# A change to a kernel

A Trainium2 kernel in Tile. Each change is traced through the code before it is run; then its result is given, and at the end why.

## The reference

~~~python
import jax, jax.numpy as jnp
from jax import lax
import numpy as np
D_MODEL = 1024
BATCH = 1
SEQ = 2048
DEPTH = 2
HEAD_DIM = 64
N_HEADS_A = D_MODEL // HEAD_DIM
WIDTH_A = N_HEADS_A * HEAD_DIM
N_Q_HEADS_B = D_MODEL // HEAD_DIM
N_KV_HEADS_B = 4
GROUP_B = N_Q_HEADS_B // N_KV_HEADS_B
WIDTH_B = N_Q_HEADS_B * HEAD_DIM
KV_WIDTH_B = N_KV_HEADS_B * HEAD_DIM
WINDOW = 128
Q_BLOCK = 128
ROT_DIM = HEAD_DIM // 4
ROPE_THETA = 500000.0
EPS = 1e-6
N_A_LAYERS = DEPTH // 2
N_B_LAYERS = DEPTH - N_A_LAYERS
kernel_name = "yoco_fox_swa_sink_hybrid"
def rmsnorm(x, g):
    xf = x.astype(jnp.float32)
    y = xf * lax.rsqrt(jnp.mean(xf * xf, axis=-1, keepdims=True) + EPS)
    return (y * g.astype(jnp.float32)).astype(x.dtype)
def partial_rope(x, positions):
    x_rot, x_pass = x[..., :ROT_DIM], x[..., ROT_DIM:]
    half = ROT_DIM // 2
    inv_freq = jnp.power(jnp.float32(ROPE_THETA), -jnp.arange(0, ROT_DIM, 2, dtype=jnp.float32) / ROT_DIM)
    ang = positions.astype(jnp.float32)[:, None] * inv_freq[None, :]
    cos = jnp.cos(ang)[None, :, None, :]
    sin = jnp.sin(ang)[None, :, None, :]
    xr = x_rot.astype(jnp.float32)
    x1, x2 = xr[..., :half], xr[..., half:]
    rot = jnp.concatenate([x1 * cos - x2 * sin, x1 * sin + x2 * cos], axis=-1)
    return jnp.concatenate([rot.astype(x.dtype), x_pass], axis=-1)
def fox_attention(q, k, v, log_f):
    b, s, h, d = q.shape
    nb = s // Q_BLOCK
    scale = HEAD_DIM ** -0.5
    c = jnp.cumsum(log_f, axis=1)
    c_k = jnp.transpose(c, (0, 2, 1))
    q_blocks = jnp.moveaxis(q.reshape(b, nb, Q_BLOCK, h, d), 1, 0)
    c_blocks = jnp.moveaxis(c_k.reshape(b, h, nb, Q_BLOCK), 2, 0)
    k_pos = jnp.arange(s)
    def block(args):
        idx, qi, ci = args
        logits = jnp.einsum('bqhd,bkhd->bhqk', qi, k, preferred_element_type=jnp.float32) * scale
        logits = logits + ci[..., :, None] - c_k[..., None, :]
        q_pos = idx * Q_BLOCK + jnp.arange(Q_BLOCK)
        causal = k_pos[None, :] <= q_pos[:, None]
        logits = jnp.where(causal, logits, -jnp.inf)
        p = jax.nn.softmax(logits, axis=-1)
        return jnp.einsum('bhqk,bkhd->bqhd', p.astype(v.dtype), v)
    out = lax.map(block, (jnp.arange(nb), q_blocks, c_blocks))
    return jnp.moveaxis(out, 0, 1).reshape(b, s, h, d)
def swa_sink_attention(q, k, v, sinks):
    b, s, hq, d = q.shape
    hkv = k.shape[2]
    g = hq // hkv
    nb = s // WINDOW
    scale = HEAD_DIM ** -0.5
    qb = q.reshape(b, nb, WINDOW, hkv, g, d)
    pad = ((0, 0), (WINDOW, 0), (0, 0), (0, 0))
    kb = jnp.pad(k, pad).reshape(b, nb + 1, WINDOW, hkv, d)
    vb = jnp.pad(v, pad).reshape(b, nb + 1, WINDOW, hkv, d)
    k_band = jnp.concatenate([kb[:, :-1], kb[:, 1:]], axis=2)
    v_band = jnp.concatenate([vb[:, :-1], vb[:, 1:]], axis=2)
    logits = jnp.einsum('bnqhgd,bnkhd->bnhgqk', qb, k_band, preferred_element_type=jnp.float32) * scale
    diff = (jnp.arange(WINDOW)[:, None] + WINDOW) - jnp.arange(2 * WINDOW)[None, :]
    in_window = (diff >= 0) & (diff < WINDOW)
    k_abs = jnp.arange(nb)[:, None] * WINDOW + jnp.arange(2 * WINDOW)[None, :] - WINDOW
    valid = in_window[None] & (k_abs >= 0)[:, None, :]
    logits = jnp.where(valid[None, :, None, None], logits, -jnp.inf)
    sink = jnp.broadcast_to(sinks.astype(jnp.float32).reshape(1, 1, hkv, g, 1, 1), logits.shape[:-1] + (1,))
    probs = jax.nn.softmax(jnp.concatenate([logits, sink], axis=-1), axis=-1)[..., :-1]
    out = jnp.einsum('bnhgqk,bnkhd->bnqhgd', probs.astype(v.dtype), v_band)
    return out.reshape(b, s, hq, d)
def setup_inputs(seed: int = 0) -> dict:
    key = jax.random.key(seed)
    ks = jax.random.split(key, 20)
    f32 = jnp.float32
    in_a = 3 * WIDTH_A + N_HEADS_A + WIDTH_A
    in_b = WIDTH_B + WIDTH_B
    return {
        "x": jax.random.normal(ks[0], (BATCH, SEQ, D_MODEL), f32),
        "positions": jnp.arange(SEQ, dtype=jnp.int32),
        "norm_a_g": 1.0 + 0.02 * jax.random.normal(ks[1], (N_A_LAYERS, D_MODEL), f32),
        "w_in_a": jax.random.normal(ks[2], (N_A_LAYERS, D_MODEL, in_a), f32) * D_MODEL ** -0.5,
        "b_forget": 3.0 + 0.1 * jax.random.normal(ks[3], (N_A_LAYERS, N_HEADS_A), f32),
        "qnorm_a_g": 1.0 + 0.02 * jax.random.normal(ks[4], (N_A_LAYERS, HEAD_DIM), f32),
        "knorm_a_g": 1.0 + 0.02 * jax.random.normal(ks[5], (N_A_LAYERS, HEAD_DIM), f32),
        "w_out_a": jax.random.normal(ks[6], (N_A_LAYERS, WIDTH_A, D_MODEL), f32) * WIDTH_A ** -0.5,
        "kv_norm_g": 1.0 + 0.02 * jax.random.normal(ks[7], (D_MODEL,), f32),
        "w_kv": jax.random.normal(ks[8], (D_MODEL, 2 * KV_WIDTH_B), f32) * D_MODEL ** -0.5,
        "knorm_b_g": 1.0 + 0.02 * jax.random.normal(ks[9], (HEAD_DIM,), f32),
        "norm_b_g": 1.0 + 0.02 * jax.random.normal(ks[10], (N_B_LAYERS, D_MODEL), f32),
        "w_in_b": jax.random.normal(ks[11], (N_B_LAYERS, D_MODEL, in_b), f32) * D_MODEL ** -0.5,
        "qnorm_b_g": 1.0 + 0.02 * jax.random.normal(ks[12], (N_B_LAYERS, HEAD_DIM), f32),
        "sinks": 0.5 * jax.random.normal(ks[13], (N_B_LAYERS, N_Q_HEADS_B), f32),
        "w_out_b": jax.random.normal(ks[14], (N_B_LAYERS, WIDTH_B, D_MODEL), f32) * WIDTH_B ** -0.5,
    }
def reference(x, positions, norm_a_g, w_in_a, b_forget, qnorm_a_g, knorm_a_g, w_out_a,
              kv_norm_g, w_kv, knorm_b_g, norm_b_g, w_in_b, qnorm_b_g, sinks, w_out_b):
    b, s, _ = x.shape
    h = x
    k_shared = None
    v_shared = None
    for layer in range(DEPTH):
        if layer < N_A_LAYERS:
            i = layer
            u = rmsnorm(h, norm_a_g[i])
            proj = u @ w_in_a[i]
            q, k, v, f_logit, gate = jnp.split(
                proj, [WIDTH_A, 2 * WIDTH_A, 3 * WIDTH_A, 3 * WIDTH_A + N_HEADS_A], axis=-1)
            q = rmsnorm(q.reshape(b, s, N_HEADS_A, HEAD_DIM), qnorm_a_g[i])
            k = rmsnorm(k.reshape(b, s, N_HEADS_A, HEAD_DIM), knorm_a_g[i])
            v = v.reshape(b, s, N_HEADS_A, HEAD_DIM)
            log_f = jax.nn.log_sigmoid((f_logit + b_forget[i]).astype(jnp.float32))
            o = fox_attention(q, k, v, log_f).reshape(b, s, WIDTH_A)
            h = h + (o * jax.nn.silu(gate)) @ w_out_a[i]
        else:
            if layer == N_A_LAYERS:
                u_kv = rmsnorm(h, kv_norm_g)
                k_s, v_s = jnp.split(u_kv @ w_kv, [KV_WIDTH_B], axis=-1)
                k_shared = partial_rope(rmsnorm(k_s.reshape(b, s, N_KV_HEADS_B, HEAD_DIM), knorm_b_g), positions)
                v_shared = v_s.reshape(b, s, N_KV_HEADS_B, HEAD_DIM)
            j = layer - N_A_LAYERS
            u = rmsnorm(h, norm_b_g[j])
            q, gate = jnp.split(u @ w_in_b[j], [WIDTH_B], axis=-1)
            q = partial_rope(rmsnorm(q.reshape(b, s, N_Q_HEADS_B, HEAD_DIM), qnorm_b_g[j]), positions)
            o = swa_sink_attention(q, k_shared, v_shared, sinks[j]).reshape(b, s, WIDTH_B)
            h = h + (o * jax.nn.silu(gate)) @ w_out_b[j]
    return h
_drawn_inputs = setup_inputs
def setup_inputs(seed=0):
    import zlib
    import numpy as np
    out = dict(_drawn_inputs(seed))
    spreads = {}
    factors = {'norm_a_g': 8.0,
     'b_forget': 4.541,
     'qnorm_a_g': 8.0,
     'knorm_a_g': 8.0,
     'kv_norm_g': 8.0,
     'knorm_b_g': 8.0,
     'norm_b_g': 8.0,
     'qnorm_b_g': 8.0,
     'sinks': 200.0}
    for name, (base, spread) in spreads.items():
        noise = np.random.default_rng([zlib.crc32(name.encode()), seed]).standard_normal(out[name].shape)
        drawn = base * np.exp(spread * noise) if base else spread * noise
        out[name] = __import__('jax').numpy.asarray(drawn.astype(out[name].dtype))
    for name, factor in factors.items():
        out[name] = (out[name] * factor).astype(out[name].dtype)
    return out
~~~

## The kernel

This version passes the check below. Parts that the changes do not touch are left out, as marked.

~~~python
import math
from contextlib import ExitStack
from functools import partial
from itertools import cycle
import numpy as np
import concourse.bass as bass
import concourse.tile as tile
from concourse import mybir
from concourse._compat import with_exitstack
F32 = mybir.dt.float32
F32R = mybir.dt.float32r
BF16 = mybir.dt.bfloat16
I16 = mybir.dt.int16
I32 = mybir.dt.int32
AF = mybir.ActivationFunctionType
ALU = mybir.AluOpType
AX = mybir.AxisListType
PSUM = bass.MemoryType.PSUM
DRAM = bass.MemoryType.DRAM
P = 128
S = 2048
D = 1024
NTB = S // P
NDT = D // P
H = 16
HD = 64
NKV = 4
G = H // NKV
CH = 512
NCH = S // CH
EPS = 1e-6
NEG = -1e30
ROT = 16
THETA = 500000.0
V_LAG = 3
AHEAD = 13
SUM_LAG = 5
LOAD_AT = 7
PREP_AT = (284, 298)
RAW_AT = 302
KEPT = 2 * 3 * NDT
PAIRS_LOADED = 5
PAIRS_READY = 2
KV_LOAD_AT = 1
KV_SPLIT_AT = 3
NORM_AHEAD = 2
LOADED_AHEAD = 3
QK_LAG = 1
FACTOR_AT = 7
ROW_AT = 2
JOBS_AT = (0, 3, 6, 9)
MAX_AT = 5
EARLY = 24
REST_AT = 3
VECTORS_AT = 8
ANGLES_AT = 11
FORGET_AT = (1, 5, 8, 9, 10, 11)
T_LAG_B = 3
V_LAG_B = 4
O_LAG_B = 8
B_AHEAD = 8
B_LOAD_AT = 6
B_SPLIT_AT = 4
FEED_1 = 0
FEED_2 = 6
SLOTS = dict(big=8, st=4, wr=2, wh=9, wl=9, sq=2, qn=2, rows=1, rot=1, ro1=1, ro2=2)
BANKS = dict(b2=3, pa=1, pb=1)
BANKS_B = dict(b2=2, fl=1, pa=2, pb=1)
BANKS_ATT = dict(sc=3, mx=1, pa=1, pb=1, ac=1)
def r_(ap):
    return ap.bitcast(F32R)
def f_(ap):
    return ap.bitcast(F32)
class Pairs:
    def __init__(self, trunk, w):
        self.t, self.w = trunk, w
        self.tiles, self.raws, self.W, self.Y = {}, {}, {}, {}
        self.loaded = self.ready = 0
    def load(self, s, tags=("wh", "wl", "wh", "wl")):
        self.tiles[s] = [self.t.sb(tag, [P, CH]) for tag in tags]
        self.t.gated_load(s // NDT, s % NDT, self.tiles[s])
        self.loaded = s + 1
    def prepare(self, s):
        if s % 4 == 0:
            self.Y[s // 4] = self.t.sb("big", [P, 4, 2, CH], F32R)
        self.t.gated(self.y(s), self.tiles.pop(s))
        self.ready = s + 1
    def y(self, s):
        return self.Y[s // 4][:, s % 4]
    def weight_load(self, p, to=None):
        self.raws[p] = self.t.sb("st", [P, D]) if to is None else to
        self.t.nc.sync.dma_start(out=self.raws[p], in_=self.w[p * P : (p + 1) * P, :])
    def weight_split(self, p):
        nc = self.t.nc
        if p % 2 == 0:
            both = self.t.sb("big", [P, 2, 2, D], F32R)
            self.W[p], self.W[p + 1] = both[:, 0], both[:, 1]
        h, lo = (self.W[p][:, k] for k in range(2))
        raw = self.raws.pop(p)
        nc.scalar.copy(h, raw)
        nc.vector.tensor_tensor(lo, raw, f_(h), ALU.subtract)
    def step(self, s):
        while self.loaded < min(s + PAIRS_LOADED + 1, NCH * NDT):
            self.load(self.loaded)
        if self.ready < min(s + PAIRS_READY + 1, NCH * NDT):
            self.prepare(self.ready)
        if s + PAIRS_READY < NDT:
            self.weight_split(s + PAIRS_READY)
        if s + NDT // 2 < NDT:
            self.weight_load(s + NDT // 2)
class Trunk:
    def __init__(self, ctx, tc, a, out):
        self.ctx, self.tc, self.nc, self.a, self.out = ctx, tc, tc.nc, a, out
        dr = ctx.enter_context(tc.tile_pool(name="dram", bufs=1, space=DRAM))
        self.d = {
            name: dr.tile(shape, F32, name=name, tag=name)
# ... lines 117 to 135 left out
        self.const = ctx.enter_context(tc.tile_pool(name="const", bufs=1))
        self.mem = ctx.enter_context(tc.tile_pool(name="mem", bufs=1))
# ... lines 138 to 140 left out
    def sb(self, tag, shape, dt=F32, bufs=None):
        return self.mem.tile(shape, dt, name=tag, tag=tag, bufs=bufs or SLOTS[tag])
    def psum(self, banks):
        if self.acc_open is not None:
            self.acc_open.__exit__(None, None, None)
            self.acc_open = None
        if banks is not None:
            self.banks = banks
            self.acc_open = self.tc.tile_pool(
                name="acc", bufs=1, space=PSUM, reuse_waits="tile"
            )
            self.acc = self.acc_open.__enter__()
    def ps(self, tag, shape):
        return self.acc.tile(shape, F32, name=tag, tag=tag, bufs=self.banks[tag])
    def constants(self):
        nc, cp, a = self.nc, self.const, self.a
        def select(view, src, pattern, base, cm, fill):
            nc.gpsimd.affine_select(
                out=view, in_=src, pattern=pattern, compare_op=ALU.is_ge,
                fill=fill, base=base, channel_multiplier=cm,
            )
        def tile_(name, shape, dt=F32):
            return cp.tile(shape, dt, name=name, tag=name)
        self.ones = tile_("ones", [P, P])
        nc.gpsimd.memset(self.ones, 1.0)
        self.tri = tile_("tri", [P, P])
        select(self.tri, self.ones, [[1, P]], 0, -1, 0.0)
        self.ident = tile_("ident", [P, P])
        select(self.ident, self.tri, [[-1, P]], 0, 1, 0.0)
        self.fold = tile_("fold", [P, 32])
        nc.vector.tensor_tensor(self.fold, self.ident[:, :32], self.ident[:, 32:64], ALU.add)
        for c in (64, 96):
            nc.vector.tensor_tensor(self.fold, self.fold, self.ident[:, c : c + 32], ALU.add)
        nc.vector.tensor_single_scalar(self.fold, self.fold, 2.0, ALU.mult)
        self.identb = tile_("identb", [P, P], BF16)
        nc.vector.tensor_copy(self.identb, self.ident)
        self.mask_s = tile_("mask_s", [P, 2, P], BF16)
        nc.gpsimd.memset(self.mask_s, 0.0)
        for i in range(2):
            select(self.mask_s[:, i], self.mask_s[:, i], [[1, P]], 0, -1, NEG)
        self.band = tile_("band", [P, 2, P], BF16)
        nc.gpsimd.memset(self.band[:, 0], 0.0)
        select(self.band[:, 0, :], self.band[:, 0, :], [[-1, P]], 0, 1, NEG)
        nc.vector.tensor_tensor(self.band[:, 1], self.tri, self.ident, ALU.subtract)
        self.loads = []
        warm = tile_("warm", [P, 1])
        nc.scalar.activation(warm, self.ones[:, :1], AF.Sqrt)
        def vector(name, n, views):
            t = tile_(name, [P, n])
            for rows, src in views:
                self.loads.append((t[rows], src))
            return t
        def column(name, src, n):
            return vector(name, n, [(slice(0, P), src.rearrange("(t p) -> p t", p=P))])
        def pair_column(name, src):
            col = src.rearrange("(p o) -> p o", o=1)
            return vector(name, 1, [(slice(0, HD), col), (slice(HD, P), col)])
        def row(name, src, n):
            return vector(name, n, [(slice(0, P), src.to_broadcast([P, n]))])
        self.g_a = column("g_a", a["norm_a_g"][0], NDT)
        self.bf = row("bf", a["b_forget"], H)
# ... lines 202 to 209 left out
    def load_vectors(self, loads):
        for t, src in loads:
            self.tc.keep_in_program_order(
                self.nc.sync.dma_start(out=t, in_=src, allow_slow_non_contiguous=True)
            )
    def vectors(self):
        nc = self.nc
        self.load_vectors(self.loads[1:])
        for t in (self.g_qb, self.g_kb):
            for s in range(2):
                nc.vector.memset(t[s * HD : s * HD + ROT, :], 1.0)
        nc.vector.tensor_single_scalar(self.g_qb, self.g_qb, HD**-0.5, ALU.mult)
    def angles(self):
        nc, a = self.nc, self.a
        sh = [P, NTB, 8]
        pi = self.sb("sq", [P, NTB], I32)
        self.tc.keep_in_program_order(
            nc.sync.dma_start(
# ... lines 228 to 230 left out
        )
        pf = self.sb("qn", [P, NTB])
        nc.vector.tensor_copy(pf, pi)
        inv = np.power(
# ... lines 235 to 240 left out
        nc.vector.tensor_scalar(
            k, ang, float(np.float32(1.0 / (2.0 * math.pi))), magic, ALU.mult, ALU.add
        )
        nc.vector.tensor_single_scalar(k, k, magic, ALU.subtract)
        c1 = 6.28125
        c2 = float(np.float32(round((2 * math.pi - c1) * 2.0**20) / 2.0**20))
        c3 = float(np.float32(2 * math.pi - c1 - c2))
        for c in (c1, c2, c3):
            nc.vector.scalar_tensor_tensor(ang, k, -c, ang, ALU.mult, ALU.add)
        cst = self.const.tile([P, 2, NTB, 8], F32, name="cossin", tag="cossin")
        cs, sn = cst[:, 0], cst[:, 1]
        lim = 3.1415925
        nc.vector.tensor_scalar(sn, ang, lim, -lim, ALU.min, ALU.max)
        nc.vector.tensor_single_scalar(cs, sn, -1.0, ALU.mult)
        nc.vector.tensor_tensor(cs, cs, sn, ALU.max)
        nc.vector.tensor_scalar(cs, cs, -1.0, float(np.float32(math.pi / 2)), ALU.mult, ALU.add)
        nc.scalar.activation(cst, cst, AF.Sin)
        self.cs, self.sn = cs, sn
    def rotary(self, g):
        nc = self.nc
        t = self.sb("rot", [P, 2, NTB, ROT])
        C, T = t[:, 0], t[:, 1]
        def gb(lo):
            return g[:, lo : lo + 8].unsqueeze(1).to_broadcast([P, NTB, 8])
        nc.vector.tensor_tensor(C[:, :, :8], self.cs, gb(0), ALU.mult)
        nc.vector.tensor_tensor(C[:, :, 8:], self.cs, gb(8), ALU.mult)
        nc.vector.scalar_tensor_tensor(T[:, :, :8], self.sn, -1.0, gb(8), ALU.mult, ALU.mult)
        nc.vector.tensor_tensor(T[:, :, 8:], self.sn, gb(0), ALU.mult)
        return C, T
    def flip(self, out, in_):
        return self.nc.tensor.transpose(out, in_, self.ident)
    def rstd(self, sm, n, count, ss=None, out=None):
        nc = self.nc
        ss_, v, r, t = (sm[:, i, :n] for i in range(4))
        ss = ss_ if ss is None else ss
        nc.vector.tensor_scalar(v, ss, 1.0 / count, EPS, ALU.mult, ALU.add)
        nc.scalar.activation(t, v, AF.Sqrt)
        nc.vector.reciprocal(r, t)
        nc.vector.tensor_tensor(t, r, r, ALU.mult)
        nc.vector.scalar_tensor_tensor(t, t, -0.5, v, ALU.mult, ALU.mult)
        out = r if out is None else out
        nc.vector.scalar_tensor_tensor(out, t, 1.5, r, ALU.add, ALU.mult)
        return out
    def load_block(self, src, tb):
        xt = self.sb("wr" if tb % 2 and tb < NTB - 4 else "st", [P, D])
        if len(src.shape) == 4:
            self.nc.sync.dma_start(out=xt.rearrange("p (c t) -> p c t", t=P), in_=src[tb])
        else:
            self.nc.sync.dma_start(out=xt, in_=src[tb * P : (tb + 1) * P, :])
        return xt
    def split_block(self, xt, turned, uh, ul):
        nc = self.nc
        if turned:
            u = xt.rearrange("p (c t) -> p c t", t=P)
        else:
            u = self.ps("b2", [P, NDT, P])
            for dt in range(NDT):
                self.flip(u[:, dt, :], xt[:, dt * P : (dt + 1) * P])
        nc.scalar.copy(uh, u)
        nc.vector.tensor_tensor(ul, u, f_(uh), ALU.subtract)
    def block_squares(self, xt):
        nc = self.nc
        nc.scalar.activation(xt, xt, AF.Square)
        sums = self.sb("ro2", [P, P])
        nc.vector.tensor_reduce(sums, xt.rearrange("p (c t) -> p t c", t=P), AX.X, ALU.add)
        return sums
    def block_sums(self, both, tb):
        nc = self.nc
        ps = self.ps("pa", [P, 2])
        for i, sums in enumerate(both):
            self.tc.keep_in_program_order(
                nc.tensor.matmul(
                    ps[:, i : i + 1], sums, self.ones[:, :1], start=True, stop=True
                )
            )
        return ps
    def rstd_row(self, r, i):
        nc = self.nc
        ps = self.ps("pa", [NTB, P])
        self.tc.keep_in_program_order(self.flip(ps, r))
        row = self.sb("ro1", [NTB, P])
        nc.vector.tensor_single_scalar(row, ps, 0.5 if i else 1.0, ALU.mult)
        nc.sync.dma_start(out=self.d["rr"][i].rearrange("(b t) -> b t", t=P), in_=row)
# ... lines 324 to 359 left out
    def weights_ahead(self, src, g, hs, ls):
        raws = {}
        for i in range(KV_SPLIT_AT - KV_LOAD_AT + NDT // 2):
# ... lines 363 to 376 left out
            yield
    def split_weight(self, h, lo, raw, gain):
        nc = self.nc
        return (
            nc.scalar.activation(h, raw, AF.Copy, scale=gain),
            nc.vector.scalar_tensor_tensor(lo, raw, gain, f_(h), ALU.mult, ALU.subtract),
        )
    def qk_norm(self, ps, nh, tb, rope, r0):
# ... lines 385 to 394 left out
        if rope is not None:
            C, T = rope
            t1, t2 = self.sb("ro1", [P, nh, ROT]), self.sb("ro2", [P, nh, ROT])
            def bc(tab, lo, n):
                return tab[:, tb, lo : lo + n].unsqueeze(1).to_broadcast([P, nh, n])
            nc.vector.tensor_tensor(t1, qn[:, :, :ROT], bc(C, 0, ROT), ALU.mult)
# ... lines 401 to 404 left out
    def qk_transpose(self, qn, nh, gain, stage, t0, tag):
        nc = self.nc
        np_ = nh // 2
        tps = self.ps(tag, [P, np_, P])
        qf = qn.rearrange("p h d -> p (h d)")
        for j in range(np_):
            self.flip(tps[:, j, :], qf[:, j * P : (j + 1) * P])
        hv, lv = (s[:, :, t0 : t0 + P] for s in stage)
        nc.scalar.activation(r_(hv), tps, AF.Copy, scale=gain)
        nc.vector.scalar_tensor_tensor(r_(lv), tps, gain, hv, ALU.mult, ALU.subtract)
    def qk_store(self, stage, dst, p0, np_, t0, w, hi_first):
        view = dst.rearrange("(p s) r t -> s r p t", s=2)
        for which, t in enumerate(stage):
            r0 = 0 if hi_first == (which == 0) else HD
            for s in range(2):
                self.nc.sync.dma_start(
                    out=view[s, r0 : r0 + HD, p0 : p0 + np_, t0 : t0 + w],
                    in_=t[s * HD : (s + 1) * HD],
                )
    def v_tile(self, ps, nh, dst, r0):
        nc = self.nc
        st = self.sb("sq" if nh <= 4 else "st", [P, nh, P])
        pv = ps.rearrange("p (h d) -> p h d", d=HD)
        nc.scalar.activation(r_(st[:, :, :HD]), pv, AF.Copy, scale=r0)
        nc.vector.scalar_tensor_tensor(
            r_(st[:, :, HD:]), pv, r0, st[:, :, :HD], ALU.mult, ALU.subtract
        )
        nc.sync.dma_start(out=dst, in_=st)
    def factor_rows(self, i, ch):
        rows = self.sb("rows", [P, CH])
        self.nc.sync.dma_start(
            out=rows,
            in_=self.d["rr"][i : i + 1, ch * CH : (ch + 1) * CH].to_broadcast([P, CH]),
        )
        return rows
    def to_row(self, m, row):
        nc = self.nc
        for j in range(4):
            nc.sync.dma_start(
                out=f_(row[:, j * P : (j + 1) * P]), in_=f_(m[:, j : j + 1]),
                allow_slow_non_contiguous=True,
            )
# ... lines 447 to 451 left out
        def parts(tb):
            ch, t0 = divmod(tb * P, CH)
            if ch not in uh:
                uh[ch] = self.sb("big", [P, NDT, CH], F32R)
                ul[ch] = self.sb("big", [P, NDT, CH], F32R)
            return (u[ch][:, :, t0 : t0 + P] for u in (uh, ul))
        def load(tb):
            blocks[tb] = xt = self.load_block(src, tb)
            if not turned:
                _, junk = parts(tb)
                if tb % 2 == 0:
                    small[tb] = self.sb("sm", [P, 4, 8], bufs=4)
                ss = small[tb // 2 * 2][:, 0, tb % 2 : tb % 2 + 1]
                nc.scalar.activation(
                    junk, xt.rearrange("p (c t) -> p c t", t=P), AF.Square, accum_out=ss
                )
        def fetch(n, loads=()):
            while done[0] < min(n, NTB):
                load(done[0])
                done[0] += 1
                for other in loads:
                    other()
                loads = ()
        def upto(n, loads=()):
            while done[1] < min(n, NTB):
                fetch(done[1] + LOADED_AHEAD, loads)
                loads = ()
                tb = done[1]
                self.split_block(blocks[tb], turned, *parts(tb))
                done[1] += 1
        def factor(tb, dt):
            both = (tb, tb + 1)
            if tb % 2:
                return
            if turned and dt == 0:
                for b in both:
                    blocks[b] = self.block_squares(blocks[b])
            if dt == FACTOR_AT:
                sm = self.sb("sm", [P, 4, 8], bufs=4) if turned else small[tb]
                ss = self.block_sums([blocks[b] for b in both], tb) if turned else None
                self.rstd(sm, 2, D, ss=ss, out=factors[:, tb : tb + 2])
        return upto, factor, uh, ul, factors, fetch
    def projections(self, normed, groups, row, later=None, pre=None, hook=None, first=None):
# ... lines 495 to 499 left out
            def load_raw(dt):
                g0 = groups[0]
                nc.sync.dma_start(
                    out=raw0[:, dt : dt + 2, :],
                    in_=g0["w"][dt * P : (dt + 2) * P, g0["c0"] : g0["c0"] + CH].rearrange(
                        "(k p) c -> p k c", p=P
                    ),
                )
# ... lines 508 to 514 left out
        SW = 2 * P
        stages = {}
        z, forget = None, []
        def finish(q, qn, tb):
            t0 = (tb * P) % SW
            np_ = q["nh"] // 2
            if t0 == 0:
                stages[0] = tuple(self.sb("st", [P, np_, SW]) for _ in range(2))
            self.qk_transpose(qn, q["nh"], q["gain"], stages[0], t0, ("pa", "pb")[tb % 2])
            if t0 + P == SW:
                self.qk_store(
                    stages[0], q["dst"], q["p0"], np_, tb * P - t0, SW, q["hi_first"]
                )
# ... lines 528 to 530 left out
            def spill_u(ch, k, c0):
                t = (uh, ul)[k]
                c = slice(c0, c0 + NDT // 2)
                tc.keep_in_program_order(
                    nc.sync.dma_start(
                        out=spill[ch, k, c].rearrange("c p t -> p c t"), in_=f_(t[ch][:, c])
                    )
                )
            def split_w(dt):
                g = gain[:, dt : dt + 1]
                raw, hi, lo = (self.sb("st", [P, D]) for _ in range(3))
                nc.sync.dma_start(out=raw, in_=wg[dt * P : (dt + 1) * P, cg : cg + D])
                nc.scalar.activation(r_(hi), raw, AF.Copy, scale=g)
                nc.vector.scalar_tensor_tensor(r_(lo), raw, g, hi, ALU.mult, ALU.subtract)
                for k, t in enumerate((hi, lo)):
                    nc.sync.dma_start(
                        out=wsplit[:, :, dt // 2, k, dt % 2, :].rearrange("f p x -> p f x"),
                        in_=t.rearrange("p (f x) -> p f x", x=P),
                    )
# ... lines 550 to 554 left out
        for gi, grp in enumerate(groups):
            x2 = grp.get("extra")
            n = grp["n"] + (x2[1] if x2 else 0)
            if gi or first is None:
                W = self.weights(
                    grp["w"], grp["c0"], grp["n"], grp["gain"], x2, ahead=None if gi else raw0
                )
            else:
                W = first
# ... lines 564 to 643 left out
    def forget(self, z):
# ... lines 645 to 649 left out
        def logs():
            self.log_sigmoid(z, e, u, d, r)
        def running():
# ... lines 653 to 663 left out
            nc.vector.tensor_tensor(z, inb, e, ALU.add)
        def rows(ch):
            sc = -float(HD) ** 0.5
            tr = self.ps(("pa", "pb")[ch % 2], [H, 4, P])
# ... lines 668 to 680 left out
    def log_sigmoid(self, z, e, u, d, r):
        nc = self.nc
        nc.vector.tensor_single_scalar(e, z, -1.0, ALU.mult)
        nc.vector.tensor_tensor(e, e, z, ALU.min)
        nc.scalar.activation(e, e, AF.Exp)
        nc.vector.tensor_single_scalar(u, e, 1.0, ALU.add)
        nc.vector.scalar_tensor_tensor(d, u, -1.0, e, ALU.add, ALU.subtract)
        nc.vector.reciprocal(r, u)
        nc.vector.tensor_tensor(d, d, r, ALU.mult)
        nc.scalar.activation(u, u, AF.Ln)
        nc.vector.tensor_tensor(u, u, d, ALU.subtract)
        nc.vector.scalar_tensor_tensor(r, z, 0.0, u, ALU.min, ALU.subtract)
    def attention_a(self, op):
# ... lines 694 to 704 left out
        NSB = CH // 32
# ... lines 706 to 711 left out
        def load_max(h):
            kb, qb = kbt[:67, h % 2, :], qbt[:67, h % 2, :]
            heads[h] = [None, kb, None, qb, None, None]
            nc.sync.dma_start(out=f_(kb[:HD, :]), in_=d["ka"][h, HD:, :])
            nc.sync.dma_start(out=f_(kb[64:66, :]), in_=d["ca"][:, h, :])
            nc.sync.dma_start(out=f_(qb[:HD, :]), in_=d["qa"][h, :HD, :])
        def load_rest(h):
            kq = self.sb("big", [P, 2, S], F32R)
            nc.sync.dma_start(out=f_(kq[:, 0, :]), in_=d["ka"][h])
            nc.sync.dma_start(out=f_(kq[:, 1, :]), in_=d["qa"][h])
            if h % 2 == 0:
                v2 = self.sb("big", [P, 2, NTB, P], F32R)
            else:
                v2 = heads[h - 1][5]
            v = v2[:, h % 2]
            nc.sync.dma_start(out=f_(v), in_=d["va"][h].rearrange("(n p) e -> p n e", p=P))
            heads[h][0], heads[h][2] = kq[:, 0, :], kq[:, 1, :]
            heads[h][4:] = v, v2
        def sums(u):
            h, ch = units[u]
            nc.vector.tensor_reduce(
                part[:, h % 2, ch, :], state[u][0].rearrange("p (b i) -> p b i", i=32),
                AX.X, ALU.add, apply_transpose=True,
            )
# ... lines 736 to 787 left out
        def blocks(ch, p):
            if p < 2 * ch:
                return [(2 * p, 0, 512, 0), (2 * p + 1, 0, 512, 512)]
            if p == 2 * ch:
                return [(2 * p, 0, 512, 0), (2 * p + 1, 128, 384, 512)]
            return [(2 * p, 256, 256, 0), (2 * p + 1, 384, 128, 256)]
# ... lines 794 to 895 left out
        def more_pieces(n):
            nonlocal loaded
            while len(pieces) < n and loaded < H:
                load_max(loaded)
                if loaded:
                    load_rest(loaded)
                for ch in range(NCH):
                    pieces.extend(max_pieces(loaded, ch))
                loaded += 1
# ... lines 905 to 910 left out
        def ahead(target):
            nonlocal done
            while done < min(target, len(pieces)):
                pieces[done]()
                done += 1
# ... lines 916 to 922 left out
        filler, fed, total = gate(), 0, NCH * NDT * NDT * 3
        gate_bank, weight_slots, rest = "pb", cycle(["wr"]), False
        def feed(n, pause=False):
            nonlocal fed, rest
            if pause and rest:
                rest = False
                return
            while fed < min(total, n):
                next(filler, None)
                fed += 1
                if pause and fed % (3 * NDT) == 0:
                    rest = True
                    break
        pending, due = [], []
        for n, (u, p) in enumerate(steps):
            h, ch = units[u]
            if n % per_head == LOAD_AT and h + 1 < H:
# ... lines 940 to 951 left out
            while due and due[0][0] <= n:
                recips(*due.pop(0)[1])
            feed((total - KEPT) * (n + 1) // len(steps), pause=True)
            if n == RAW_AT:
                raw = self.sb("big", [P, NDT // 2, D])
                for p in range(NDT // 2):
                    op.weight_load(p, raw[:, p])
            if n in PREP_AT:
                op.load(PREP_AT.index(n), ("qn", "wh", "qn", "wl"))
# ... lines 961 to 963 left out
        for item in pending:
            values(item)
            feed(fed + NDT)
        gate_bank = "pb"
        for _, args in due:
            recips(*args)
        for p in range(PAIRS_READY):
            op.weight_split(p)
        for _ in filler:
            pass
    def gated_load(self, ch, p, tiles):
        nc, d = self.nc, self.d
        rows, cols = slice(p * P, (p + 1) * P), slice(ch * CH, (ch + 1) * CH)
        m, c, g, rb = tiles
        nc.sync.dma_start(out=m, in_=d["om"][rows, cols])
        nc.sync.dma_start(out=c, in_=d["oc"][rows, cols])
        nc.sync.dma_start(out=g, in_=d["gt"][rows, cols])
        for s in range(2):
            h = 2 * p + s
# ... lines 983 to 986 left out
    def gated(self, y, tiles):
        nc = self.nc
        m, c, g, rb = tiles
        yh, yl = (y[:, k] for k in range(2))
        nc.gpsimd.tensor_tensor(m, m, c, ALU.add)
        nc.vector.tensor_tensor(m, m, rb, ALU.mult)
        nc.vector.tensor_tensor(m, m, g, ALU.mult)
        nc.scalar.copy(yh, m)
        nc.vector.tensor_tensor(yl, m, f_(yh), ALU.subtract)
    def out_a(self, op, res, dst, ahead, fetch, norm):
        nc = self.nc
        xr = None
        for s in range(NCH * NDT):
            ch, p = divmod(s, NDT)
            last = p == NDT - 1
            if p == 0:
                acc = [self.ps("b2", [P, 2, CH]) for _ in range(3)]
                bank = [[a[:, n] for n in range(2)] for a in acc]
                bank.append([self.ps(t, [P, CH]) for t in ("pa", "pb")])
                xr = self.sb("big", [P, CH // P, D])
            if 1 <= p <= CH // P:
                t0 = ch * CH + (p - 1) * P
                nc.sync.dma_start(out=xr[:, p - 1], in_=res[t0 : t0 + P, :])
            if s == NDT:
                self.gk16 = self.sb("part", [P, ROT], bufs=1)
# ... lines 1012 to 1018 left out
            for tb in range(CH // P):
                for nh in range(2):
                    for i, (k, j) in enumerate(((0, 0), (0, 1), (1, 0))):
                        nc.tensor.matmul(
                            bank[tb][nh], op.y(s)[:, k, tb * P : (tb + 1) * P],
                            op.W[p][:, j, nh * CH : (nh + 1) * CH],
                            start=(p == 0 and i == 0), stop=(last and i == 2),
                        )
                    if last and tb == CH // P - 1:
                        x_ = xr[:, tb, nh * CH : (nh + 1) * CH]
                        nc.vector.tensor_tensor(x_, bank[tb][nh], x_, ALU.add)
                if last:
                    if tb < CH // P - 1:
                        x_ = xr[:, tb].rearrange("p (n c) -> p n c", n=2)
                        nc.vector.tensor_tensor(x_, acc[tb], x_, ALU.add)
                    t0 = ch * CH + tb * P
                    nc.sync.dma_start(out=dst[t0 : t0 + P, :], in_=xr[:, tb])
                    if ch == NCH - 1 and tb == CH // P - 2:
                        norm(1)
    def attention_b(self, w_out, res, dst):
        nc, d = self.nc, self.d
        units = [(i, g) for i in range(NTB) for g in range(NKV)]
        N = len(units)
        blk, st, dvs, operands = {}, {}, {}, {}
        def load(i):
            k0 = max(i - 1, 0) * P
            w = (i + 1) * P - k0
            ts_ = slice(i * P, (i + 1) * P)
            if i < 2:
                operands[i] = self.sb("big", [P, 4 * 1024], F32R)
            t = operands[i % 2]
            qa = t[:, : H * P].rearrange("p (h q) -> p h q", q=P)
            ka = t[:, H * P : H * P + NKV * 256].rearrange("p (g k) -> p g k", k=256)
            k2 = t[:, H * P + NKV * 256 :].rearrange("p (g k) -> p g k", k=256)
            kd = d["kb"][:, :, k0 : k0 + w]
            nc.sync.dma_start(out=f_(qa), in_=d["qb"][:, :, ts_].rearrange("h r t -> r h t"))
            nc.sync.dma_start(out=f_(ka[:, :, :w]), in_=kd.rearrange("g r t -> r g t"))
            if i < 2:
                nc.gpsimd.memset(f_(k2[:HD]), 0.0)
            nc.sync.dma_start(
                out=f_(k2[HD:, :, :w]), in_=kd[:, :HD, :].rearrange("g r t -> r g t")
            )
            blk[i] = [ka, k2, qa, None, None, w]
        def load_v(i):
            ts_ = slice(i * P, (i + 1) * P)
            v = self.sb(("qn", "qn", "rows")[i % 3], [P, NKV, P], F32R)
            nc.sync.dma_start(
                out=f_(v), in_=d["vb"][:, ts_, :].rearrange("g t e -> t g e")
            )
            g = yg[:, 2 + i % 2, :].rearrange("p (c t) -> p c t", t=P)
            nc.sync.dma_start(out=g, in_=d["gtb"][:, ts_].rearrange("(c p) t -> p c t", p=P))
            blk[i][3:5] = v, g
        def scores(u):
# ... lines 1072 to 1074 left out
            for h in range(G):
                for j, k in enumerate((ka, k2)):
                    nc.tensor.matmul(
                        ps[:, h, 2 * P - w :], qa[:, g * G + h, :], k[:, g, :w],
                        start=j == 0, stop=j == 1,
                    )
            lg = ps[:, :, P:]
            if i == 0:
                m = self.band[:, 0].unsqueeze(1).to_broadcast([P, G, P])
                nc.vector.tensor_tensor(lg, lg, m, ALU.add)
            else:
                m = self.band[:, 1].bitcast(I16).unsqueeze(1).to_broadcast([P, G, P])
# ... lines 1087 to 1098 left out
        def norm_weights(u):
            pf, rs = st[u]
            self.tc.keep_in_program_order(nc.vector.reciprocal(rs, rs))
            nc.gpsimd.tensor_tensor(
                pf, pf, rs.unsqueeze(2).to_broadcast([P, G, P]), ALU.mult
            )
            st[u] = pf
        def weights_t(u):
# ... lines 1107 to 1113 left out
            nc.scalar.copy(ph, ps)
            nc.vector.tensor_tensor(pl, ps, f_(ph), ALU.subtract)
            if i:
                tri = self.tri.unsqueeze(1).to_broadcast([P, 2 * G, P])
                nc.gpsimd.tensor_tensor(
                    own.rearrange("p k h q -> p (k h) q"),
                    f_(both).rearrange("p k h q -> p (k h) q"), tri, ALU.mult,
                )
            st[u] = (ph, pl, own[:, 0], own[:, 1])
        def differences(i):
            v, before = f_(blk[i][3]), f_(blk[i - 1][3])
            t = self.sb("wl", [P, NKV, P])
            nc.gpsimd.tensor_tensor(t, v, before, ALU.subtract)
            t_ = t[:, :, :HD]
            nc.gpsimd.tensor_tensor(t_, t_, t[:, :, HD:], ALU.add)
            dv = self.sb("wh", [P, NKV, P], F32R)
            nc.scalar.copy(dv[:, :, :HD], t_)
            nc.gpsimd.tensor_tensor(dv[:, :, HD:], t_, f_(dv[:, :, :HD]), ALU.subtract)
            dvs[i] = dv
        def values(u):
# ... lines 1134 to 1140 left out
                terms = ((v, ph), (v, pl))
            pv = self.ps("pa", [P, G, P])
            for n_, (v, src) in enumerate(terms):
                nc.tensor.matmul(
                    pv.rearrange("p h q -> p (h q)"), v[:, g, :],
                    src.rearrange("p h q -> p (h q)"),
                    start=n_ == 0, stop=n_ == len(terms) - 1,
                )
            cr = self.sb("wr", [HD, G, P])
            nc.scalar.copy(cr, pv[HD:])
            y = pv[:, 1::2, :]
            for s in (1, 0):
                nc.vector.tensor_tensor(
                    y[s * HD : (s + 1) * HD], pv[:HD, s::2, :], cr[:, s::2, :], ALU.add
                )
            pr = slice(g * G // 2, (g + 1) * G // 2)
            nc.vector.tensor_tensor(y, y, blk[i][4][:, pr, :], ALU.mult)
            yh, yl = (yt(i, k, pr) for k in range(2))
            nc.scalar.copy(yh, y)
            nc.vector.tensor_tensor(yl, y, f_(yh), ALU.subtract)
        yg = self.sb("big", [P, 4, 1024])
        yv = yg[:, :2, :].rearrange("p k (c t) -> p k c t", t=P)
        odd, php = [], None
        def yt(i, k, pr):
            if i % 2 == 0:
                return r_(yv[:, k, pr, :])
            t = odd[k][pr.start // 4]
            return t[:, pr.start % 4 : pr.start % 4 + pr.stop - pr.start, :]
        W, raws = [[None] * 2 for _ in range(2)], {}
        def weight_load(j):
            half, t = 1 - j // 4, j % 4 * 2
            raws[j] = self.sb("wr", [P, 2, CH])
            nc.sync.dma_start(
                out=raws[j],
                in_=w_out[t * P : (t + 2) * P, half * CH : (half + 1) * CH].rearrange(
                    "(k p) c -> p k c", p=P
                ),
            )
        def weight_split(j):
            half, t = 1 - j // 4, j % 4 * 2
            if t % 4 == 0:
                W[half][t // 4] = self.sb("big", [P, 2, 4, CH], F32R)
            h, lo = (W[half][t // 4][:, k, t % 4 : t % 4 + 2, :] for k in range(2))
            raw = raws.pop(j)
            nc.scalar.copy(h, raw)
            nc.vector.tensor_tensor(lo, raw, f_(h), ALU.subtract)
        load(0)
        load_v(0)
        yield
        self.psum(BANKS_B)
        def project():
            for i in range(NTB):
                rows = slice(i * P, (i + 1) * P)
                for nh in range(2) if i else (1, 0):
                    ns = slice(nh * CH, (nh + 1) * CH)
                    xr = self.sb("sq", [P, CH])
                    nc.sync.dma_start(out=xr, in_=res[rows, ns])
                    ps = self.ps("fl" if (i, nh) == (NTB - 1, 0) else "pb", [P, CH])
                    for p in range(NDT):
                        for n_, (y, k) in enumerate(((0, 0), (0, 1), (1, 0))):
                            nc.tensor.matmul(
                                ps, yt(i, y, slice(p, p + 1))[:, 0, :],
                                W[nh][p // 4][:, k, p % 4, :],
                                start=(p == 0 and n_ == 0), stop=(p == NDT - 1 and n_ == 2),
                            )
                            if n_ == 2 and p == NDT - 1:
                                nc.vector.tensor_tensor(xr, ps, xr, ALU.add)
                                nc.sync.dma_start(out=dst[rows, ns], in_=xr)
                            yield
        filler, fed, total = project(), 0, NTB * 2 * NDT * 3
        def feed(n):
            nonlocal fed
            while fed < min(n, total):
                next(filler, None)
                fed += 1
        per = total // N
        for n in range(N + V_LAG_B):
            if n < N:
                scores(n)
            if 0 < n <= N:
                norm_weights(n - 1)
            if n == T_LAG_B:
                php = self.sb("big", [P, 2, 2, 2, G, P], F32R)
            if n == V_LAG_B + NKV:
                odd += [[self.sb(t, [P, 4, P], F32R) for _ in range(2)] for t in ("wh", "wl")]
            if 0 <= n - B_SPLIT_AT < NDT:
                weight_split(n - B_SPLIT_AT)
            if 0 <= n + 1 - B_SPLIT_AT < NDT:
                weight_load(n + 1 - B_SPLIT_AT)
            o = (n - O_LAG_B) * per
            feed(o + FEED_1)
            if n % NKV == 1 and NKV < n < N:
                differences(n // NKV)
            if 0 <= n - T_LAG_B < N:
                weights_t(n - T_LAG_B)
            feed(o + FEED_2)
            if 0 <= n - V_LAG_B < N:
                values(n - V_LAG_B)
            feed(o + per)
            if n < N:
                i, g = units[n]
                if g == NKV - 2 and i + 1 < NTB:
                    load(i + 1)
                if g == NKV - 1 and i + 1 < NTB:
                    load_v(i + 1)
            yield
        feed(total)
    def layer_a(self):
        a, d = self.a, self.d
        x, w = a["x"][0], a["w_in_a"][0]
        def group(c0, heads, extra=None, **parts):
            return dict(w=w, c0=c0, n=heads * HD, gain=self.g_a, extra=extra, **parts)
        def q_(h0, nh, c0=0):
            return dict(nh=nh, gain=self.g_qa, dst=d["qa"], p0=h0 // 2, hi_first=True, c0=c0)
        def k_(h0, nh):
            return dict(nh=nh, gain=self.g_ka, dst=d["ka"], p0=h0 // 2, hi_first=False, c0=0)
        def v_(h0, nh):
            return dict(c0=0, nh=nh, h0=h0, dst=d["va"])
        groups = [
            group(2 * D, 8, v=v_(0, 8)),
# ... lines 1261 to 1269 left out
        def hook(tb, dt):
            if (tb, dt) == (MAX_AT, 0) or tb >= MAX_AT + 3 and dt in (1, 4, 6):
                next(steps)
# ... lines 1273 to 1286 left out
    def layer_b(self, normed, first):
        a, d = self.a, self.d
        w = a["w_in_b"][0]
        groups = [
            dict(
                w=a["w_kv"], c0=0, n=CH, gain=self.g_kv,
                qk=dict(
                    nh=NKV, gain=self.g_kb, dst=d["kb"], p0=0, c0=0, hi_first=True,
                    rope=self.gk16,
                ),
                v=dict(c0=NKV * HD, nh=NKV, h0=0, dst=d["vb"]),
            )
        ]
        for hf in range(2):
            groups.append(
                dict(
                    w=w, c0=hf * CH, n=CH, gain=self.g_b,
                    qk=dict(
                        nh=8, gain=self.g_qb, dst=d["qb"], p0=hf * 4, c0=0, hi_first=False,
                        rope=self.gq16,
                    ),
# ... lines 1308 to 1314 left out
        def hook(n):
            if n == B_LOAD_AT or n >= NTB - B_AHEAD:
                next(steps)
        self.projections(normed, groups, 1, hook=hook, first=first)
# ... lines 1319 to 1321 left out
def yoco_kernel(ctx: ExitStack, tc: tile.TileContext, a: dict, out: bass.AP):
    t = Trunk(ctx, tc, a, out)
    t.constants()
    t.layer_b(*t.layer_a())
_INS = [
# ... lines 1327 to 1329 left out
def kernel(**inputs):
# ... lines 1331 to 1333 left out
    arrays, a = {}, {}
    x = np.asarray(inputs["x"]).reshape(NTB, P, NDT, P)
    inputs["x_t"] = x.transpose(0, 3, 2, 1)
    for name in _INS + ["x_t"]:
        v = np.ascontiguousarray(inputs[name])
        arrays[f"in_{name}"] = v
        a[name] = nc.dram_tensor(
            f"in_{name}", v.shape, mybir.dt.from_np(v.dtype), kind="ExternalInput"
        ).ap()
    out = nc.dram_tensor("out_h", (1, S, D), F32, kind="ExternalOutput").ap()
# ... lines 1344 to 1348 left out
~~~

## The check

Each version is built for the chip and then run in the instruction-level simulator with its race detector on. The run must end, and the outputs must be finite and agree with the reference within bounds. A version can fail by a data race, a semaphore race, a deadlock, NaN or inf, wrong values, a read of memory that it has not written, or a refusal by the build. The simulator fills memory that was never written with NaN and refuses most reads of bytes that still belong to an earlier tile. Tile gives a tile its slot at its first write; tiles of one tag take their slots in the order in which the code first writes them, while other ready work may be reordered; a deadlock over slots is found when the kernel is built.

## Change 1, to the kernel above

~~~diff
--- before.py
+++ after.py
@@ -61,6 +61,7 @@
 B_AHEAD = 8
 B_LOAD_AT = 6
 B_SPLIT_AT = 4
+LOW_BY_GPSIMD = (5, 7)
 FEED_1 = 0
 FEED_2 = 6
 SLOTS = dict(big=8, st=4, wr=2, wh=9, wl=9, sq=2, qn=2, rows=1, rot=1, ro1=1, ro2=2)
@@ -1183,7 +1184,8 @@
             h, lo = (W[half][t // 4][:, k, t % 4 : t % 4 + 2, :] for k in range(2))
             raw = raws.pop(j)
             nc.scalar.copy(h, raw)
-            nc.vector.tensor_tensor(lo, raw, f_(h), ALU.subtract)
+            engine = nc.gpsimd if j in LOW_BY_GPSIMD else nc.vector
+            engine.tensor_tensor(lo, raw, f_(h), ALU.subtract)
         load(0)
         load_v(0)
         yield
@@ -1196,18 +1198,23 @@
                     xr = self.sb("sq", [P, CH])
                     nc.sync.dma_start(out=xr, in_=res[rows, ns])
                     ps = self.ps("fl" if (i, nh) == (NTB - 1, 0) else "pb", [P, CH])
-                    for p in range(NDT):
-                        for n_, (y, k) in enumerate(((0, 0), (0, 1), (1, 0))):
-                            nc.tensor.matmul(
-                                ps, yt(i, y, slice(p, p + 1))[:, 0, :],
-                                W[nh][p // 4][:, k, p % 4, :],
-                                start=(p == 0 and n_ == 0), stop=(p == NDT - 1 and n_ == 2),
-                            )
-                            if n_ == 2 and p == NDT - 1:
-                                nc.vector.tensor_tensor(xr, ps, xr, ALU.add)
-                                nc.sync.dma_start(out=dst[rows, ns], in_=xr)
-                            yield
-        filler, fed, total = project(), 0, NTB * 2 * NDT * 3
+                    cw = CH // 2 if (i, nh) == (NTB - 1, 1) else CH
+                    for c in range(0, CH, cw):
+                        cs = slice(c, c + cw)
+                        for p in range(NDT):
+                            for n_, (y, k) in enumerate(((0, 0), (0, 1), (1, 0))):
+                                nc.tensor.matmul(
+                                    ps[:, cs], yt(i, y, slice(p, p + 1))[:, 0, :],
+                                    W[nh][p // 4][:, k, p % 4, cs],
+                                    start=(p == 0 and n_ == 0), stop=(p == NDT - 1 and n_ == 2),
+                                )
+                                if n_ == 2 and p == NDT - 1:
+                                    nc.vector.tensor_tensor(xr[:, cs], ps[:, cs], xr[:, cs], ALU.add)
+                                    nc.sync.dma_start(
+                                        out=dst[rows, ns][:, cs], in_=xr[:, cs]
+                                    )
+                                yield
+        filler, fed, total = project(), 0, (NTB * 2 + 1) * NDT * 3
         def feed(n):
             nonlocal fed
             while fed < min(n, total):
~~~

### Trace

1. Hunks in order.
   - Constant `LOW_BY_GPSIMD = (5, 7)`.
   - `weight_split(j)`: the low part `lo` of an output-weight piece goes to GpSimd for j = 5 and 7. Touched: tag "wr" (`raw`), tag "big" (`W[half][t // 4]`).
   - `project()`: for `(i, nh) == (15, 1)` the 512 columns run as two passes of 256. Touched: PSUM tag "pb", `xr` of tag "sq", `W` columns, `dst` columns.
   - `total` becomes (32 + 1) * 8 * 3 = 792; it was 768.

2. The name and the index. `LOW_BY_GPSIMD` is a module constant, and the test uses `j`, the argument of `weight_split`. It runs at n = 4..11 with j = n - 4, so j = 5 falls at n = 9 and j = 7 at n = 11. For j = 5, half = 0 and t = 2, which gives `W[0][0][:, k, 2:4, :]`. For j = 7, t = 6 gives `W[0][1][:, k, 2:4, :]`. Those tiles are created at j = 4 and j = 6 because t % 4 == 0 there, so the views exist.

3. Is the GpSimd operation legal? `raw` is [P, 2, CH] in "wr", `h` and `lo` are [P, 2, CH] views of a "big" tile, all SBUF. No PSUM operand appears. The output dtype is F32R. `differences` holds the same form in this file: `nc.gpsimd.tensor_tensor(dv[:, :, HD:], t_, f_(dv[:, :, :HD]), ALU.subtract)` with `dv` as F32R. The dtype and the operation are therefore accepted on that engine. The arithmetic is one fp32 subtraction, and the low part keeps its meaning.

4. Who orders the new reader? `h` is written by `nc.scalar.copy(h, raw)` and read by GpSimd, and `raw` arrives by DMA. These are accesses to tracked tiles, so both waits are generated. The reader of `lo` is the matmul on `W[nh][p // 4][:, k, p % 4, cs]` with k = 1. It is traced after the split: `(0, 0)` starts at fed = 24, because i = 0 runs nh in the order (1, 0). Feed reaches 24 at the end of n = 9, since o = (n - 8) * 12. At n = 10 it runs fed 24..35, that is p = 0..3, needing j = 4 and 5, split at n = 8 and 9. At n = 11, p = 4..7 need j = 6 and 7, and the j = 7 split precedes the feeds of that trip. Every read follows its write in the trace.

5. Can the "wr" slots lock up? There are two slots. At n = 9 the order is split(5), load(6), then `cr` in `values(5)`. `raw` 5 must be released by the scalar copy and the GpSimd subtract. Before that subtract, GpSimd holds in code order `norm_weights(8)`. That needs only the scores of unit 8 and its reciprocal, neither of which uses "wr" in the printed lines. Part of `scores` is left out, but its products are `pf` and `rs`. The subtract itself needs the DMA of `raw` 5, traced at n = 8 into a slot freed by older readers. `weights_t(6)` comes after the subtract on GpSimd, and the matmuls of `values(5)` rest on `weights_t(5)`, traced one trip earlier. No chain returns to the slot. At n = 11 the same holds, with load(8) skipped because `n + 1 - B_SPLIT_AT` = 8 is not below NDT.

6. The yield count. `project()` yields 24 times for each of 31 units and 48 times for the last, 744 + 48 = 792, equal to `total`. `per = total // N` = 792 // 64 = 12, and the old 768 // 64 is also 12, so the interleaving is unchanged. On the last trip, n = 67, `feed(o + per)` reaches 59 * 12 + 12 = 720, which is i = 15 about to begin. `values(63)` is traced on that same trip before it. `feed(total)` then runs the remaining 72 steps. The last step executes the final add and store before its yield. Nothing is dropped.

7. The order of accumulation in the split bank. For `(15, 1)` the tag is "pb", one bank, [P, 512]. Pass c = 0 writes columns 0..255 with 24 matmuls, start at p = 0, n_ = 0. Pass c = 256 then starts again in the same bank. The Trainium skill's PSUM page says a starting matmul clears the written-bits over the whole 2 KiB bank and not the data. Does that harm the first half? Its 24th matmul is issued earlier, and TensorE matmuls complete in program order by the TensorE page. Nothing accumulates into columns 0..255 afterwards, so only bits are lost. The second half overwrites first, then adds on bits it set itself.

8. Can the Vector read of columns 0..255 collide with TensorE writing columns 256..511? The PSUM page makes any two engines on one bank and quadrant a collision, disjoint columns included. The next `nc.tensor.matmul` of pass 2 is traced after `nc.vector.tensor_tensor(xr[:, cs], ps[:, cs], ...)`. Tile tracks banks and serializes any same-bank pair of two engines within a tensor, so the pass 2 start waits for the add. In the other direction, the add of pass 2 waits for the last matmul. Each order is generated despite the disjoint columns.

9. `xr` and the store. One DMA loads all 512 columns, and both adds wait for it. The first store reads `xr[:, 0:256]` while the second add writes 256..511, so the bytes are disjoint. Each store follows its own add through the tile dependency. `dst[rows, ns][:, cs]` is [128, 256] within columns 512..1023: first 512..767, then 768..1023, covering the block once. The slot of `xr` is the last of its tag here.

10. Shapes: `ps[:, cs]` is [128, 256], the stationary is [128, 128], the moving is [128, 256] of F32R. When cw = CH the loop runs once with cs = 0..512, identical to before. The `(15, 0)` unit keeps "fl", and its bank is a different one. No new tile or larger tile is allocated.

11. Weighing. No step leaves a fault. The riskiest access is the add reading half of "pb" while the other half starts to accumulate in the same bank. It is closed by tracing the add before the next `start` matmul and by Tile's bank-level ordering. A smaller risk is the later release of the "wr" slots by GpSimd, closed by the code order in step 5. The forecast is that the version passes.

Verdict before the run: it passes the check (chance of passing: 88 in 100).

### Result

The version passed the check. It also gave the right result on a Trainium2 chip.

## Why change 1 passed

A near version produced NaN or inf:

~~~text
output 0 (1, 2048, 1024): relative error nan (under 2e-2 is asked for); farthest at (0, 1920, 768): nan for 30.55786895751953; 32768 of 2097152 elements are not finite
~~~

From that version to this one:

~~~diff
--- before.py
+++ after.py
@@ -1215,5 +1215,5 @@
                                     )
                                 yield
-        filler, fed, total = project(), 0, NTB * 2 * NDT * 3
+        filler, fed, total = project(), 0, (NTB * 2 + 1) * NDT * 3
         def feed(n):
             nonlocal fed
~~~

The most breakable place is the step count of a hand-driven generator. `feed` calls `next(filler, None)` only while `fed < min(n, total)`, so `total` must be at least the number of yields in `project()`; extra calls on a finished generator do nothing. Units of 24 yields (NDT * 3) make up 31 of the 32, and the last, `(15, 1)`, runs two column passes of 24. That is 744 + 48 = 792, which `(NTB * 2 + 1) * NDT * 3` gives. This rule comes from the code.

The near version kept `NTB * 2 * NDT * 3` = 768. Its last step ended the pass over columns 512..767 of rows 1920..2047, with add and store. The second pass, columns 768..1023, was never traced, so its store did not exist. That leaves 128 * 256 = 32768 elements of the output unwritten, and the simulator fills unwritten memory with NaN. The message names exactly that: farthest at (0, 1920, 768), 32768 elements not finite.

The pacing is untouched, because 792 // 64 and 768 // 64 are both 12. The other risk, `start` on the second half clearing the written-bits of the whole bank, does no harm: the first half has finished accumulating, and the PSUM page says only bits are cleared. The add of the first half is traced before that matmul and shares its bank.

The trace in hindsight. Step 6 decided it: 744 + 48 = 792 yields against a `total` of 792, with 72 steps left after feed reaches 720. The near version's message confirms that count from the other side. Step 5 rested partly on the left-out lines of `scores`, for the claim that unit 8 uses no "wr" slot; the successful build settles that no slot deadlock exists. Steps 7 and 8, on the shared bank, are settled in the simulator by the pass, and the separate chip run gave the right result.

To carry over. When a change adds iterations inside a generator that a feeder advances up to a fixed `total`, recount the yields against that constant and check that the last store lies within it.
